# A change to a kernel

A Trainium2 kernel in Tile. Each change is traced through the code before it is run; then its result is given, and at the end why.

## The inputs

From the reference program:

~~~python
D_MODEL = 1024
BATCH = 1
SEQ = 256
DEPTH = 2
N_HEADS = 16
HEAD_DIM = D_MODEL // N_HEADS
ROPE_DIM = HEAD_DIM // 4
ROPE_THETA = 500000.0
ATTN_SCALE = HEAD_DIM ** -0.5
DILATED_PAIRS = ((128, 1), (512, 4), (2048, 16))
N_DIL = len(DILATED_PAIRS)
BAND_BLOCK = 128
MOBA_BLOCK = 256
MOBA_TOPK = 3
MOBA_QCHUNK = 128
D_FF = 2816
CONV_WIDTH = 3
RMS_EPS = 1e-6
N_LAYERS_A = (DEPTH + 1) // 2
N_LAYERS_B = DEPTH // 2
kernel_name = "hybrid_dilated_moba_convffn"
_drawn_inputs = setup_inputs
def setup_inputs(seed: int = 0) -> dict:
    key = jax.random.key(seed)
    ks = jax.random.split(key, 16)
    hd_all = N_HEADS * HEAD_DIM
    def w(k, shape, fan_in):
        return jax.random.normal(k, shape, jnp.float32) * fan_in ** -0.5
    def gain(k, shape):
        return 1.0 + 0.1 * jax.random.normal(k, shape, jnp.float32)
    return {
        'x': jax.random.normal(ks[0], (BATCH, SEQ, D_MODEL), jnp.float32),
        'attn_norm': gain(ks[1], (DEPTH, D_MODEL)),
        'a_w_qkv': w(ks[2], (N_LAYERS_A, D_MODEL, 3 * N_DIL * hd_all), D_MODEL),
        'a_q_norm': gain(ks[3], (N_LAYERS_A, N_DIL, HEAD_DIM)),
        'a_k_norm': gain(ks[4], (N_LAYERS_A, N_DIL, HEAD_DIM)),
        'a_w_o': w(ks[5], (N_LAYERS_A, hd_all, D_MODEL), hd_all),
        'b_w_qkv': w(ks[6], (N_LAYERS_B, D_MODEL, 3 * hd_all), D_MODEL),
        'b_q_norm': gain(ks[7], (N_LAYERS_B, HEAD_DIM)),
        'b_k_norm': gain(ks[8], (N_LAYERS_B, HEAD_DIM)),
        'b_w_o': w(ks[9], (N_LAYERS_B, hd_all, D_MODEL), hd_all),
        'ffn_norm': gain(ks[10], (DEPTH, D_MODEL)),
        'ffn_w_up': w(ks[11], (DEPTH, D_MODEL, 2 * D_FF), D_MODEL),
        'ffn_conv_w': w(ks[12], (DEPTH, CONV_WIDTH, 2 * D_FF), CONV_WIDTH),
        'ffn_conv_b': 0.01 * jax.random.normal(ks[13], (DEPTH, 2 * D_FF), jnp.float32),
        'ffn_w_down': w(ks[14], (DEPTH, D_FF, D_MODEL), D_FF),
    }
def setup_inputs(seed=0):
    import zlib
    import numpy as np
    out = dict(_drawn_inputs(seed))
    spreads = {}
    factors = {'a_q_norm': 2.836,
     'a_k_norm': 2.823,
     'b_q_norm': 3.488,
     'b_k_norm': 3.897,
     'ffn_conv_b': 5.261}
    for name, (base, spread) in spreads.items():
        noise = np.random.default_rng([zlib.crc32(name.encode()), seed]).standard_normal(out[name].shape)
        drawn = base * np.exp(spread * noise) if base else spread * noise
        out[name] = __import__('jax').numpy.asarray(drawn.astype(out[name].dtype))
    for name, factor in factors.items():
        out[name] = (out[name] * factor).astype(out[name].dtype)
    return out
~~~

## The kernel

This version passes the check below.

~~~python
from contextlib import ExitStack
import numpy as np
import concourse.bass as bass
import concourse.tile as tile
from concourse import mybir
from concourse.masks import make_identity
from concourse._compat import with_exitstack
F32 = mybir.dt.float32
F32R = mybir.dt.float32r
I32 = mybir.dt.int32
AF = mybir.ActivationFunctionType
ALU = mybir.AluOpType
AX = mybir.AxisListType
P = 128
D = 1024
S = 256
NH = 16
HD = 64
NG = 3
DFF = 2816
NFB = DFF // P
PK = 8 + 128 + 128 + 2 * 8 * NFB
EPS = 1e-6
HS = 4
SW = HS * HD
NSEC = NH // HS
NEG = -1.0e30
PAIRS = ((128, 1), (512, 4), (2048, 16))
RAW, WB, QB, TB, AHEAD = 4, 8, 5, 6, 5
WARM = 9
FINE = 4
PUMPS = (0, 0, 2, 2, 1, 1, 1, 1, 1)
SPARE = {152 + 3 * i + 2 for i in range(6)}
OUT_UNITS = ((0, 0), (0, 1), (1, 0), (1, 1), (0, 2), (1, 2), (0, 3), (1, 3))
OUT_ORDER = (((1, 0, 0, 1), (1, 1, 0, 1), (2, 0, 2, 3), (0, 1, 2), (1, 0, 4, 5), (0, 0, 6), (0, 0, 7), (0, 1, 3), (1, 1, 4),
              (1, 1, 5), (0, 1, 6), (0, 1, 7)),
             tuple((1, 0, u) for u in range(8)) + tuple((int(u < 6), 1, u) for u in range(8)))
def r32(ap):
    return ap.bitcast(F32)
class Stream:
    def __init__(self, nc, pool, srcs, spare):
        self.nc, self.pool, self.srcs, self.spare = nc, pool, srcs, spare
        self.raw, self.parts = [], []
        self.taken = self.free = self.done = 0
        self.gone = set()
    def load(self, n=RAW):
        while len(self.raw) < min(len(self.srcs), self.done + n):
            src = self.srcs[len(self.raw)]
            t = self.pool.tile(list(src.shape), F32, name="raw", bufs=RAW)
            if len(src.shape) > 3 and src.shape[2] > 1:
                for i in range(src.shape[1]):
                    self.nc.sync.dma_start(t[:, i], src[:, i])
            else:
                self.nc.sync.dma_start(t, src)
            self.raw.append(t)
    @staticmethod
    def pieces(i):
        return (slice(0, 1), slice(1, 2)) if i < FINE else (slice(None),)
    def start(self, n=1):
        for _ in range(n):
            if len(self.parts) < min(len(self.srcs), self.free + WB):
                raw = self.raw[len(self.parts)]
                hi = self.pool.tile(list(raw.shape), F32R, name="whi", bufs=WB)
                lo = self.pool.tile(list(raw.shape), F32R, name="wlo", bufs=WB)
                for i in self.pieces(len(self.parts)):
                    self.nc.scalar.activation(hi[:, i], raw[:, i], AF.Copy)
                self.parts.append((hi, lo))
    def finish(self, n=WB):
        while self.done < len(self.parts) and n > 0:
            n -= 1
            hi, lo = self.parts[self.done]
            e = self.nc.gpsimd if self.done in self.spare else self.nc.vector
            for i in self.pieces(self.done):
                e.tensor_sub(lo[:, i], self.raw[self.done][:, i], r32(hi[:, i]))
            self.done += 1
            self.load()
    def pump(self, n=1):
        self.start(n)
        self.finish()
    def take(self, n):
        while len(self.parts) < self.taken + n:
            k = len(self.parts)
            self.pump()
            assert len(self.parts) > k
        self.taken += n
        return [(i, *self.parts[i]) for i in range(self.taken - n, self.taken)]
    def release(self, *units):
        self.gone.update(u[0] for u in units)
        while self.free in self.gone:
            self.free += 1
@with_exitstack
def trunk_kernel(ctx, tc, x, a_w_qkv, a_w_o, b_w_qkv, b_w_o, ffn_norm, ffn_w_up, ffn_w_down, gains, pack, mask_a, mask_b,
                 x_t, out):
    nc = tc.nc
    cp = ctx.enter_context(tc.tile_pool(name="cp", bufs=1))
    wp = ctx.enter_context(tc.tile_pool(name="wp", bufs=1))
    bp = ctx.enter_context(tc.tile_pool(name="bp", bufs=1))
    sp = ctx.enter_context(tc.tile_pool(name="sp", bufs=1))
    ps = ctx.enter_context(tc.tile_pool(name="ps", bufs=1, space=bass.MemoryType.PSUM))
    ctx.enter_context(tc.manual_schedule())
    def qkv_cols(w, k0, nk, c0, n, stride):
        row = w.shape[1]
        return bass.AP(tensor=w.tensor, offset=w.offset + k0 * P * row + c0,
                       ap=[[row, P], [P * row, nk], [stride, n], [1, SW]])
    def qkv_units(w, ng):
        h3 = ng * NH * HD
        for sec in range(NSEC):
            for g in range(ng):
                c0 = g * NH * HD + sec * SW
                yield from (qkv_cols(w, 2 * u, 2, c0, 2, h3) for u in range(4))
            c0 = 2 * h3 + sec * SW
            if ng == 3:
                yield from (qkv_cols(w, 2 * u, 2, c0, 2, NH * HD) for u in range(4))
                c0 += 2 * NH * HD
            yield from (qkv_cols(w, 4 * u, 4, c0, 1, SW) for u in range(2))
    def out_units(w):
        wv = w.rearrange("(k p) n -> p k n", p=P)
        for n, u in OUT_UNITS:
            yield wv[:, 2 * u:2 * u + 2, n * 512:(n + 1) * 512]
    NPAIR = NFB // 2
    NT = 3
    DOWNS = {f: (2 * f - 4, 2 * f - 3) for f in range(2, NPAIR - NT + 2)}
    def ffn_units(l):
        wu = ffn_w_up[l].rearrange("(k p) n -> p k n", p=P)
        wd = ffn_w_down[l].rearrange("(b p) n -> p b n", p=P)
        for f in range(NPAIR):
            for j in range(2):
                c0 = j * DFF + f * 2 * P
                yield from (wu[:, 4 * h:4 * h + 4, c0:c0 + 2 * P] for h in range(2))
            yield from (wd[:, b, :] for b in DOWNS.get(f, ()))
        for b in range(NFB - 2 * NT, NFB):
            yield wd[:, b, :]
    ws = Stream(nc, wp, [u for l, (q, ng, o) in enumerate(((a_w_qkv[0], NG, a_w_o[0]), (b_w_qkv[0], 1, b_w_o[0])))
                         for it in (qkv_units(q, ng), out_units(o), ffn_units(l)) for u in it], SPARE)
    now = [0]
    first, pre, mid, post = {}, {}, {}, {}
    def at(table, dt, fn, *args):
        table.setdefault(now[0] + dt, []).append((fn, args))
    def turn(fn, pump=2):
        t = now[0]
        ws.start(min(pump, 1 if len(ws.parts) - ws.taken >= AHEAD else 2))
        for f, a in first.pop(t, ()):
            f(*a)
        ws.finish(1)
        for f, a in pre.pop(t, ()):
            f(*a)
        ws.finish()
        if fn is not None:
            fn()
        for f, a in post.pop(t, ()):
            f(*a)
        now[0] += 1
    xr = cp.tile([P, 2, D], F32, name="xr")
    def gain_row(l):
        g = cp.tile([P, D], F32, name="gain", bufs=1)
        nc.gpsimd.dma_start(g, ffn_norm[l:l + 1, :].to_broadcast([P, D]))
        return g
    def load_T(c, h):
        nc.sync.dma_start(x_T[c][:, h * 512:(h + 1) * 512], x_t[:, c, h * 512:(h + 1) * 512])
    gn = cp.tile([P, 2, 8], F32, name="gn")
    nc.sync.dma_start(gn, gains.rearrange("p (l k) -> p l k", l=2))
    x_T = [xr[:, c, :] for c in range(2)]
    load_T(0, 0)
    ident = cp.tile([P, P], F32, name="ident")
    make_identity(nc, ident)
    ones = cp.tile([P, 1], F32, name="ones")
    nc.gpsimd.memset(ones, 1.0)
    ws.load(2)
    load_T(1, 0)
    load_T(0, 1)
    ws.load(3)
    load_T(1, 1)
    ws.load(4)
    pk = cp.tile([P, PK], F32, name="pk")
    nc.sync.dma_start(pk, pack)
    mA = cp.tile([P, 768], F32, name="mA")
    mB = cp.tile([P, 384], F32, name="mB")
    gcol = pk[:, 0:8].rearrange("p (j g) -> p j g", j=2)
    tabs = [pk[:, 8 + 64 * l:72 + 64 * l].rearrange("p (c j d) -> p c j d", c=2, j=2) for l in range(2)]
    gbf = pk[:, 136:264].rearrange("p (m d) -> p m d", d=16)
    cwT = [pk[:, 264 + l * 176:440 + l * 176] for l in range(2)]
    CG = cp.tile([P, 2, 4, 2, 16], F32, name="CG")
    SG = cp.tile([P, 2, 4, 2, 16], F32, name="SG")
    gqk = cp.tile([P, 4], F32, name="gqk")
    def gain_tables():
        for tab, m0, m1 in ((tabs[0], 0, 6), (tabs[1], 6, 8)):
            for c in range(2):
                n = m1 - m0
                g = gbf[:, m0:m1]
                o = CG[:, c].rearrange("p g j d -> p (g j) d")[:, m0:m1]
                nc.gpsimd.tensor_mul(o, tab[:, c, 0:1, :].to_broadcast([P, n, 16]), g)
                o = SG[:, c].rearrange("p g j d -> p (g j) d")[:, m0:m1]
                nc.gpsimd.tensor_mul(o[:, :, 0:8], tab[:, c, 1:2, 0:8].to_broadcast([P, n, 8]), g[:, :, 8:16])
                nc.gpsimd.tensor_mul(o[:, :, 8:16], tab[:, c, 1:2, 8:16].to_broadcast([P, n, 8]), g[:, :, 0:8])
        nc.gpsimd.tensor_mul(gqk, gcol[:, 0, :], gcol[:, 1, :])
        nc.gpsimd.memset(gqk[0:16, :], 1.0)
        nc.gpsimd.memset(gqk[64:80, :], 1.0)
    MAGIC = 1597463007.0
    def rsqrt_pool(ssq, scale, keep=None):
        e = nc.gpsimd
        n = ssq.shape[-1]
        def new(name, dt=F32):
            return sp.tile([P, 2 * HS], dt, name=name, bufs=2)[:, 0:n]
        v = new("rs_v")
        e.tensor_scalar(v, ssq, scale, EPS, op0=ALU.mult, op1=ALU.add)
        yi = new("rs_y", I32)
        e.tensor_scalar(yi, v.bitcast(I32), -0.5, MAGIC, op0=ALU.mult, op1=ALU.add)
        y = yi.bitcast(F32)
        for cubic in (True, False):
            t, s = new("rs_t"), new("rs_s")
            y2 = new("rs_y2") if cubic or keep is None else keep
            e.tensor_mul(t, y, y)
            e.tensor_mul(t, t, v)
            if cubic:
                e.tensor_scalar(s, t, 0.375, -1.25, op0=ALU.mult, op1=ALU.add)
                e.tensor_mul(s, s, t)
                e.tensor_scalar(s, s, 1.875, None, op0=ALU.add)
            else:
                e.tensor_scalar(s, t, -0.5, 1.5, op0=ALU.mult, op1=ALU.add)
            e.tensor_mul(y2, s, y)
            y = y2
        return y
    def rsqrt_rows(acc, scale):
        w = sp.tile([P, 4], F32, name="rn_v", bufs=2)
        nc.vector.tensor_scalar(w[:, 0:1], acc[:, 0:1], 64 * scale, 64 * EPS, op0=ALU.mult, op1=ALU.add)
        nc.vector.scalar_tensor_tensor(w[:, 1:2], acc[:, 1:2], 64 * scale, w[:, 0:1], op0=ALU.mult, op1=ALU.add)
        yi = sp.tile([P, 1], I32, name="rn_i", bufs=2)
        nc.vector.tensor_scalar(yi, w[:, 1:2].bitcast(I32), -0.5, MAGIC - 2.0 ** 31, op0=ALU.mult, op1=ALU.add)
        nc.vector.tensor_scalar_mul(w[:, 2:3], w[:, 1:2], 0.25)
        nc.vector.tensor_scalar_mul(w[:, 3:4], w[:, 1:2], 0.0625)
        y = yi.bitcast(F32)
        for i in range(3):
            t = sp.tile([P, 1], F32, name="rn_t", bufs=2)
            nc.vector.scalar_tensor_tensor(t, y, w[:, i + 1:i + 2], y, op0=ALU.mult, op1=ALU.mult)
            y2 = sp.tile([P, 1], F32, name="rn_y" if i < 2 else "rn_r", bufs=2 if i < 2 else 4)
            nc.vector.scalar_tensor_tensor(y2, t, -3.0, y, op0=ALU.add, op1=ALU.mult)
            y = y2
        return y
    class Norm:
        def __init__(self, dst, c):
            self.dst, self.c = dst, c
            self.acc = sp.tile([P, 2], F32, name="nacc", bufs=2)
        def square(self, h):
            junk = sp.tile([P, 512], F32, name="sq", bufs=2)
            nc.scalar.activation(junk, xr[:, self.c, h * 512:(h + 1) * 512], AF.Square,
                                 accum_out=self.acc[:, h:h + 1])
        def flip(self, src, name="acc", bufs=3):
            t = ps.tile([P, 512], F32, name=name, bufs=bufs)
            for k in range(4):
                nc.tensor.transpose(t[:, k * P:(k + 1) * P], src[:, k * P:(k + 1) * P], ident)
            return t
    class FullNorm(Norm):
        def __init__(self, dst, c, gain):
            super().__init__(dst, c)
            self.gain = gain
        def scale(self):
            r = rsqrt_rows(self.acc, 1.0 / D)
            self.xn = []
            for h in range(2):
                xn = bp.tile([P, 512], F32, name="qk", bufs=4)
                sl = slice(h * 512, (h + 1) * 512)
                nc.vector.scalar_tensor_tensor(xn, xr[:, self.c, sl], r, self.gain[:, sl], op0=ALU.mult, op1=ALU.mult)
                self.xn.append(xn)
        def transpose(self, h):
            split_T(self.dst, h * 4, 4, self.c, self.flip(self.xn[h]))
    class LateNorm(Norm):
        def __init__(self, dst, c, gain):
            super().__init__(dst, c)
            self.gain = gain
        def scale(self, pool=False):
            if pool:
                s = sp.tile([P, 1], F32, name="rn_s", bufs=2)
                nc.gpsimd.tensor_add(s, self.acc[:, 0:1], self.acc[:, 1:2])
                self.r = rsqrt_pool(s, 1.0 / D, sp.tile([P, 1], F32, name="rn_r", bufs=4))
            else:
                self.r = rsqrt_rows(self.acc, 1.0 / D)
        def transpose(self, h):
            xg = bp.tile([P, 512], F32, name="qk", bufs=4)
            self.mult(h * 4, 4, self.flip(xr[:, self.c, h * 512:(h + 1) * 512], ("S", "PT")[self.c], 2), xg)
            split_T(self.dst, h * 4, 4, self.c, xg)
        def mult(self, k0, nk, t, xg):
            g = self.gain[:, k0:k0 + nk, None].to_broadcast([P, nk, P])
            nc.vector.tensor_mul(xg.rearrange("p (k t) -> p k t", t=P), t.rearrange("p (k t) -> p k t", t=P), g)
    class FirstNorm(LateNorm):
        def __init__(self, dst, c, gain, src, ssq):
            super().__init__(dst, c, gain)
            self.src, self.acc = src, ssq
            self.xg, self.sq = [], []
        def gained(self, h, n=1):
            xg = bp.tile([P, 768], F32, name=("sm", "pT")[self.c], bufs=2)
            self.xg.append(xg)
            for i in range(n):
                w = 512 // n
                self.mult(h * 4 + i * 4 // n, 4 // n, self.src[:, h * 512 + i * w:h * 512 + (i + 1) * w],
                          xg[:, i * w:(i + 1) * w])
        def split(self, k, nk):
            o = k % 4 * P
            split_T(self.dst, k, nk, self.c, self.xg[k // 4][:, o:o + nk * P])
        def square(self, h):
            sq = sp.tile([P, 512], F32, name="sq", bufs=2)
            nc.scalar.activation(sq, self.src[:, h * 512:(h + 1) * 512], AF.Square)
            self.sq.append(sq)
        def sums(self, h):
            for k in range(4):
                nc.tensor.matmul(self.acc, self.sq[h][:, k * P:(k + 1) * P], ones, start=(h == 0 and k == 0),
                                 stop=(h == 1 and k == 3))
    def split_T(dst, k0, nk, c, src_ps, spread=False):
        if spread:
            d = dst[:, k0:k0 + nk].rearrange("p k j (i a c) -> p j c k a i", a=2, c=2)[:, :, c]
            hi, lo = d[:, 0], d[:, 1]
            s = src_ps[:, 0:nk * P].rearrange("p (k a i) -> p k a i", a=2, i=64)
        else:
            cs = slice(c * P, (c + 1) * P)
            hi, lo = dst[:, k0:k0 + nk, 0, cs], dst[:, k0:k0 + nk, 1, cs]
            s = src_ps[:, 0:nk * P].rearrange("p (k t) -> p k t", t=P)
        nc.scalar.activation(hi, s, AF.Copy)
        nc.vector.tensor_sub(lo, s, r32(hi))
    def new_T():
        return cp.tile([P, 8, 2, S], F32R, name="xT", bufs=2)
    def new_acc():
        return ps.tile([P, 512], F32, name="acc", bufs=3)
    def mm3(acc, T, k, c, hi, lo, first, last):
        cs = slice(c * P, (c + 1) * P)
        nc.tensor.matmul(acc, T[:, k, 0, cs], hi, start=first, stop=False)
        nc.tensor.matmul(acc, T[:, k, 1, cs], hi, start=False, stop=False)
        nc.tensor.matmul(acc, T[:, k, 0, cs], lo, start=False, stop=last)
    def attention(xT, norms, ng, g0, mask):
        dil = ng == 3
        moff = 3 * P if dil else P
        aT = new_T()
        def product(n, done):
            nk = 4 // n
            nu = 8 // nk
            box = {}
            def part(c, u):
                def go():
                    if c == 0:
                        box[u] = ws.take(2)
                    if u == 0:
                        box["acc", c] = new_acc()
                    for i, (_, hi, lo) in enumerate(box[u]):
                        if i == 1:
                            for f, a in mid.pop(now[0], ()):
                                f(*a)
                        for kk in range(nk):
                            k = (u + i) * nk + kk
                            mm3(box["acc", c][:, 0:n * SW], xT, k, c, hi[:, kk].rearrange("p j n -> p (j n)"),
                                lo[:, kk].rearrange("p j n -> p (j n)"), k == 0, k == 7)
                    if c == 1:
                        ws.release(*box[u])
                    if u + 2 == nu:
                        done(c, box["acc", c])
                return go
            for c in range(2):
                for u in range(0, nu, 2):
                    yield part(c, u)
        def qk_block(g, res):
            res.append(None)
            def done(c, acc):
                qk = bp.tile([P, 512], F32, name="qk", bufs=4)
                late = norms[c].r if now[0] < 4 else None
                r = norms[c].r if late is None else 1.0
                nc.scalar.activation(qk, acc, AF.Copy, scale=r)
                sq = sp.tile([P, 512], F32, name="sq", bufs=2)
                nc.scalar.activation(sq, acc, AF.Square, scale=r)
                at(first, 1, head_sums, c, qk, sq, late)
            def head_sums(c, qk, sq, late):
                ssq = sp.tile([P, 8], F32, name="qssq", bufs=2)
                nc.vector.tensor_reduce(ssq, sq.rearrange("p (h d) -> p h d", d=HD), axis=AX.X, op=ALU.add)
                if late is not None:
                    for _ in range(2):
                        nc.gpsimd.tensor_scalar_mul(ssq, ssq, late)
                rs = rsqrt_pool(ssq, 1.0 / HD)
                if late is not None:
                    nc.gpsimd.tensor_scalar_mul(rs, rs, late)
                at(pre, 1, rotate, c, qk, rs)
            def rotate(c, qk, rs):
                t3 = qk.rearrange("p (h d) -> p h d", d=HD)
                nc.vector.tensor_mul(t3, t3, rs[:, :, None].to_broadcast([P, 8, HD]))
                t4 = qk.rearrange("p (j h d) -> p j h d", j=2, d=HD)
                ra = sp.tile([P, 2, HS, 16], F32, name="ra", bufs=1)
                rb = sp.tile([P, 2, HS, 16], F32, name="rb", bufs=1)
                cg = CG[:, c, g0 + g]
                sg = SG[:, c, g0 + g]
                nc.vector.tensor_mul(ra, t4[:, :, :, 0:16], cg[:, :, None, :].to_broadcast([P, 2, HS, 16]))
                for lo_, hi_ in ((0, 8), (8, 0)):
                    nc.vector.tensor_mul(rb[:, :, :, lo_:lo_ + 8], t4[:, :, :, hi_:hi_ + 8],
                                         sg[:, :, None, lo_:lo_ + 8].to_broadcast([P, 2, HS, 8]))
                nc.vector.tensor_add(t4[:, :, :, 0:16], ra, rb)
                at(post, 1, transpose, c, qk)
            def transpose(c, qk):
                if c == 0:
                    if dil and g > 0:
                        res[g] = [bp.tile([P, 2, 2, P], F32R, name="t0", bufs=TB) for _ in range(2)]
                    elif dil:
                        res[g] = [bp.tile([P, 2, 2, S], F32R, name="kT", bufs=QB) for _ in range(2)]
                    else:
                        res[g] = (bp.tile([P, 2, 2, P], F32R, name="t0", bufs=TB),
                                  bp.tile([P, 2, 2, P], F32R, name="t0", bufs=TB),
                                  bp.tile([P, 2, 2, S], F32R, name="kT", bufs=QB))
                tp = new_acc()
                for i in range(4):
                    nc.tensor.transpose(tp[:, i * P:(i + 1) * P], qk[:, i * P:(i + 1) * P], ident)
                q = tp[:, 0:2 * P].rearrange("p (r t) -> p r t", r=2)
                k = tp[:, 2 * P:4 * P].rearrange("p (r t) -> p r t", r=2)
                gk = gqk[:, g0 + g:g0 + g + 1]
                cs = slice(c * P, (c + 1) * P)
                copies, subs = [], []
                def plain(t0):
                    copies.extend(((r32(t0[:, 0]), q, 1.0), (r32(t0[:, 1]), k, gk)))
                def split(hi, lo, src, scale):
                    copies.append((hi, src, 1.0 if scale is None else scale))
                    subs.append((hi, lo, src, scale))
                if dil and g > 0:
                    plain(res[g][c])
                elif dil:
                    qT, kT = res[g]
                    split(kT[:, :, 0, cs], kT[:, :, 1, cs], k, gk)
                    split(qT[:, :, 0, cs], qT[:, :, 1, cs], q, None)
                else:
                    t0, q1, kT = res[g]
                    split(kT[:, :, 0, cs], kT[:, :, 1, cs], k, gk)
                    if c == 0:
                        plain(t0)
                    else:
                        split(q1[:, 0], q1[:, 1], q, None)
                for o, src, scale in copies:
                    nc.scalar.activation(o, src, AF.Copy, scale=scale)
                at(first, 1, second_parts, subs)
            def second_parts(subs):
                for hi, lo, src, scale in subs:
                    if scale is None:
                        nc.vector.tensor_sub(lo, src, r32(hi))
                    else:
                        nc.vector.scalar_tensor_tensor(lo, src, scale, r32(hi), op0=ALU.mult, op1=ALU.subtract)
            yield from product(2, done)
        def v_block(n, res):
            def done(c, acc):
                rt = norms[c].r
                if n == 2 or not dil:
                    res[c] = [bp.tile([P, SW], F32, name="v1", bufs=4)]
                    nc.scalar.activation(res[c][0], acc[:, 0:SW], AF.Copy, scale=rt)
                if n == 2:
                    t = bp.tile([P, 2, SW], F32, name="v2", bufs=3)
                    res[c].append(t)
                    for a in range(2):
                        r = slice(a * 64, (a + 1) * 64)
                        nc.scalar.activation(t[r, a], acc[r, SW:2 * SW], AF.Copy, scale=rt[r])
                elif dil:
                    t = res[c][1]
                    for a in range(2):
                        r = slice(a * 64, (a + 1) * 64)
                        nc.scalar.activation(t[64 - a * 64:128 - a * 64, a], acc[r, 0:SW], AF.Copy, scale=rt[r])
            yield from product(n, done)
        O = {}
        def step_A(sec, c, heads, qkT, v):
            S2 = [ps.tile([P, 512], F32, name="S", bufs=2) for _ in range(2)]
            n = 3 * P if dil else (c + 1) * P
            cs = slice(c * P, (c + 1) * P)
            parts = ((0, 0), (1, 0), (0, 1))
            for i in range(0, len(heads), 2):
                two = [(S2[h % 2], i // 2 * n, slice(h % 2 * HD, h % 2 * HD + HD), h // 2) for h in heads[i:i + 2]]
                if not dil and c == 0:
                    t0 = qkT[0][0]
                    for s2, o, rows, pr in two:
                        nc.tensor.matmul(s2[:, o:o + n], r32(t0[rows, 0, pr]), r32(t0[rows, 1, pr]),
                                         start=True, stop=True)
                    continue
                for a, b in parts:
                    for s2, o, rows, pr in two:
                        q = qkT[0][0][rows, pr, a, cs] if dil else qkT[0][1][rows, a, pr]
                        k = qkT[0][-1][rows, pr, b]
                        nc.tensor.matmul(s2[:, o:o + S], q, k, start=(a + b == 0), stop=(b == 1))
                if dil:
                    for a in range(2):
                        r = slice(a * 64, (a + 1) * 64)
                        for j in range(2):
                            t = qkT[1 + (a + j) % 2][c]
                            for s2, o, rows, pr in two:
                                oj = o + S + j * 64
                                nc.tensor.matmul(s2[r, oj:oj + 64], r32(t[rows, 0, pr, r]), r32(t[rows, 1, pr, r]),
                                                 start=True, stop=True)
            at(first, 1, step_E, sec, c, heads, v, S2, n)
        def step_E(sec, c, heads, v, S2, n):
            den = sp.tile([P, 4], F32, name="den", bufs=2)
            sm = bp.tile([P, 768], F32, name="sm", bufs=2)
            mx = sp.tile([P, 4], F32, name="mx", bufs=2)
            nb_ = sp.tile([P, 4], F32, name="nbias", bufs=2)
            for i, h in enumerate(heads):
                sl = slice(i * n, (i + 1) * n)
                o = i // 2 * n
                nc.vector.tensor_tensor_reduce(
                    out=sm[:, sl], in0=S2[h % 2][:, o:o + n], in1=mask[:, c * moff:c * moff + n], op0=ALU.add,
                    op1=ALU.max, scale=1.0, scalar=-3.0e38, accum_out=mx[:, i:i + 1])
                nc.vector.tensor_scalar_mul(nb_[:, i:i + 1], mx[:, i:i + 1], -(HD ** -0.5))
                nc.scalar.activation(sm[:, sl], sm[:, sl], AF.Exp, bias=nb_[:, i:i + 1], scale=HD ** -0.5,
                                     accum_out=den[:, i:i + 1])
            at(first, 1, step_R, heads, sm, den, n)
            at(post, 1 if dil or sec < NSEC - 1 else 2, step_T, sec, c, heads, v, sm, n)
        def step_R(heads, sm, den, n):
            rd = sp.tile([P, 4], F32, name="rd", bufs=2)
            nc.vector.reciprocal(rd[:, 0:len(heads)], den[:, 0:len(heads)])
            for i in range(len(heads)):
                sl = slice(i * n, (i + 1) * n)
                nc.vector.tensor_scalar(sm[:, sl], sm[:, sl], rd[:, i:i + 1], None, op0=ALU.mult)
        def step_T(sec, c, heads, v, sm, n):
            tot = n * len(heads)
            Tp = [ps.tile([P, 512], F32, name="PT", bufs=2) for _ in range((tot + 511) // 512)]
            for b in range(tot // P):
                o = b % 4 * P
                nc.tensor.transpose(Tp[b // 4][:, o:o + P], sm[:, b * P:(b + 1) * P], ident)
            at(pre, 1, step_V, sec, c, heads, v, Tp, tot)
        def step_V(sec, c, heads, v, Tp, tot):
            pT = bp.tile([P, 768], F32, name="pT", bufs=2)
            for i, t in enumerate(Tp):
                w = min(512, tot - i * 512)
                nc.scalar.activation(pT[:, i * 512:i * 512 + w], t[:, 0:w], AF.Copy)
            at(post, 1, step_C, sec, c, heads, v, pT)
        def step_C(sec, c, heads, v, pT):
            if heads[0] == 0:
                O[sec, c] = ps.tile([P, 512], F32, name="O", bufs=1)
            nblk = 3 if dil else c + 1
            for i in range(0, len(heads), 2):
                blocks = [(b, slice(0, P), v[b][0]) for b in range(2 if dil else nblk)]
                if dil:
                    blocks[1:1] = [(2, slice(a * 64, a * 64 + 64), v[c][1][:, a]) for a in range(2)]
                for n, (b, q, vb) in enumerate(blocks):
                    for j, h in enumerate(heads[i:i + 2]):
                        o, p = h // 2 * P, ((i + j) * nblk + b) * P
                        nc.tensor.matmul(O[sec, c][j * HD:(j + 1) * HD, o + q.start:o + q.stop],
                                         vb[:, h * HD:(h + 1) * HD], pT[:, p + q.start:p + q.stop],
                                         start=(n == 0), stop=(n == len(blocks) - 1))
            if heads[-1] == HS - 1:
                at(first, 1, split_T, aT, sec * 2, 2, c, O[sec, c], dil)
        if dil:
            plan = [(13, 0, (0, 1)), (17, 0, (2, 3)), (22, 1, (0, 1)), (26, 1, (2, 3))]
            last = [(13, 0, (0, 1)), (14, 0, (2, 3)), (15, 1, (0, 1)), (16, 1, (2, 3))]
        else:
            plan = [(5, 0, (0, 1, 2, 3)), (7, 1, (0, 1)), (9, 1, (2, 3))]
            last = [(5, 0, (0, 1, 2, 3)), (9, 1, (0, 1)), (11, 1, (2, 3))]
        pumps = PUMPS if dil else (2, 0, 0, 2, 1, 2)
        for sec in range(NSEC):
            qk, v = [], [None, None]
            for s, c, heads in (plan if sec < NSEC - 1 else last):
                at(post, s + (1 if sec == 0 and ng == 1 and c == 1 else 0), step_A, sec, c, heads, qk, v)
            gens = [qk_block(g, qk) for g in range(ng)] + ([v_block(2, v)] if ng == 3 else []) + [v_block(1, v)]
            fns = [fn for gen in gens for fn in gen]
            if sec == 0:
                fns[0:5] = [fns[i] for i in ((0, 2, 1, 3, 4) if dil else (0, 1, 4, 2, 3))]
            for i, fn in enumerate(fns):
                turn(fn, pumps[i] if sec == 0 and i < len(pumps) else 2)
        return aT
    def out_proj(l, aT, dst):
        gain = gain_row(l)
        acc, units = {}, {}
        norms = [FullNorm(dst, c, gain) for c in range(2)]
        def piece(c, *idx):
            def go():
                for n, u in idx:
                    if c == 0:
                        units[n, u] = ws.take(1)[0]
                    _, hi, lo = units[n, u]
                    if u == 0:
                        acc[c, n] = ps.tile([P, 512], F32, name="acc" if c == 0 else "S", bufs=3 - c)
                    for kk in range(2):
                        k = 2 * u + kk
                        mm3(acc[c, n], aT, k, c, hi[:, kk], lo[:, kk], k == 0, k == 7)
                    if c == 1:
                        ws.release(units[n, u])
                    if u == 3:
                        sl = xr[:, c, n * 512:(n + 1) * 512]
                        nc.vector.tensor_add(sl, acc[c, n], sl)
                        norms[c].square(n)
                        if n == 1:
                            norms[c].scale()
                            if c == 0:
                                at(post, 3, norms[c].transpose, 0)
                                at(post, 3, norms[c].transpose, 1)
            return go
        for pump, c, *us in OUT_ORDER[l]:
            turn(piece(c, *(OUT_UNITS[u] for u in us)), pump)
        at(mid, 1, norms[1].transpose, 0)
        at(post, 1, norms[1].transpose, 1)
    def ffn(xT, l, end):
        cw = cwT[l]
        dacc = []
        acts, dw = {}, {}
        st0 = [{"acc": ps.tile([P, 512], F32, name="PT", bufs=2)} for _ in range(2)]
        box = {}
        def first_up(c, j):
            def go():
                if c == 0:
                    box[j] = ws.take(2)
                if j == 0:
                    box["acc"] = new_acc()
                acc = box["acc"]
                for k in range(8):
                    if k == 4:
                        for f, a in mid.pop(now[0], ()):
                            f(*a)
                    _, hi, lo = box[j][k // 4]
                    mm3(acc[:, j * S:(j + 1) * S], xT, k, c, hi[:, k % 4], lo[:, k % 4], k == 0, k == 7)
                if c == 1:
                    ws.release(*box[j])
                if j == 1:
                    u = bp.tile([P, 512], F32, name="qk", bufs=4)
                    nc.scalar.activation(u, acc, AF.Copy)
                    at(post, 1, flip, c, u)
            return go
        def flip(c, u):
            for j in range(2):
                for e in range(2):
                    o = e * S + c * P
                    nc.tensor.transpose(st0[j]["acc"][:, o:o + P], u[:, j * S + e * P:j * S + e * P + P], ident)
            if c == 1:
                for j in range(2):
                    st0[j]["t"] = bp.tile([P, 512], F32, name="qk", bufs=4)
                    at(pre, 1 + 2 * j, conv, 0, j, st0[j])
        def up(f, j, e, st):
            def go():
                if e == 0:
                    st["u"], st["acc"] = ws.take(2), new_acc()
                    st["t"] = bp.tile([P, 512], F32, name="qk", bufs=4)
                o = st["acc"][:, e * S:(e + 1) * S]
                for k in range(8):
                    _, hi, lo = st["u"][k // 4]
                    es = slice(e * P, (e + 1) * P)
                    nc.tensor.matmul(o, hi[:, k % 4, es], xT[:, k, 0], start=(k == 0), stop=False)
                    nc.tensor.matmul(o, hi[:, k % 4, es], xT[:, k, 1], start=False, stop=False)
                    nc.tensor.matmul(o, lo[:, k % 4, es], xT[:, k, 0], start=False, stop=(k == 7))
                if e == 1:
                    ws.release(*st["u"])
                    at(first if f == NPAIR - 1 and j else pre, 1, conv, f, j, st)
            return go
        def conv(f, j, st):
            t = st["t"]
            us = [st["acc"][:, e * S:(e + 1) * S] for e in range(2)]
            ts = [t[:, e * S:(e + 1) * S] for e in range(2)]
            bs = [j * NFB + 2 * f + e for e in range(2)]
            for u, o, b in zip(us, ts, bs):
                nc.scalar.activation(o, u, AF.Identity, bias=cw[:, 132 + b:133 + b], scale=cw[:, 88 + b:89 + b])
            for d, first_tap in ((1, 44), (2, 0)):
                for u, o, b in zip(us, ts, bs):
                    nc.vector.scalar_tensor_tensor(o[:, d:S], u[:, 0:S - d], cw[:, first_tap + b:first_tap + b + 1],
                                                   o[:, d:S], op0=ALU.mult, op1=ALU.add)
            if j == 0:
                nc.scalar.activation(st["t"], st["t"], AF.Silu)
                acts[f] = st["t"]
            else:
                g = acts[f]
                nc.vector.tensor_mul(g, g, st["t"])
                ah = bp.tile([P, 2, 512], F32R, name="kT", bufs=QB)
                nc.scalar.activation(ah[:, 0], g, AF.Copy)
                nc.vector.tensor_sub(ah[:, 1], g, r32(ah[:, 0]))
                acts[f] = ah
        def down(b, c, ns=(0, 1)):
            f, e = divmod(b, 2)
            cs = slice(e * S + c * P, e * S + (c + 1) * P)
            if not dacc:
                dacc.extend([ps.tile([P, 512], F32, name=t, bufs=2) for _ in range(2)] for t in ("S", "PT"))
            if b not in dw:
                dw[b] = ws.take(1)[0]
            _, hi, lo = dw[b]
            for n in ns:
                o = dacc[c][n]
                sl = slice(n * 512, (n + 1) * 512)
                nc.tensor.matmul(o, acts[f][:, 0, cs], hi[:, sl], start=(b == 0), stop=False)
                nc.tensor.matmul(o, acts[f][:, 1, cs], hi[:, sl], start=False, stop=False)
                nc.tensor.matmul(o, acts[f][:, 0, cs], lo[:, sl], start=False, stop=(b == NFB - 1))
            if c == 1 and ns[-1] == 1:
                ws.release(dw[b])
        def downs(b):
            def go():
                for c in range(2):
                    down(b, c)
            return go
        for c in range(2):
            for j in range(2):
                turn(first_up(c, j), 2 * c)
        for f in range(1, NPAIR):
            for j in range(2):
                st = {}
                for e in range(2):
                    turn(up(f, j, e, st), 1 if f == 1 and (j, e) != (1, 0) else 2)
                    if j == 1 and f in DOWNS:
                        turn(downs(DOWNS[f][e]))
        rest = list(range(NFB - 2 * NT, NFB))
        def tail(c, bs, ns):
            def go():
                for b in bs:
                    down(b, c, ns)
                if bs[-1] == NFB - 1:
                    for n in ns:
                        sl = slice(n * 512, (n + 1) * 512)
                        nc.vector.tensor_add(xr[:, c, sl], dacc[c][n], xr[:, c, sl])
                        end(c, n)
            return go
        for pump, c, b, *ns in ((1, 0, 0, 0, 1), (1, 0, 2, 0, 1), (0, 1, 0, 0, 1), (2, 0, 4, 0), (1, 0, 4, 1),
                                (0, 1, 2, 0, 1), (0, 1, 4, 0), (0, 1, 4, 1)):
            turn(tail(c, rest[b:b + 2], ns), pump)
    xT = new_T()
    ssq = ps.tile([P, 512], F32, name="O", bufs=1)
    norms = [FirstNorm(xT, c, gn[:, 0], x_T[c], ssq[:, c:c + 1]) for c in range(2)]
    def ready(n):
        for h in range(2):
            n.transpose(h)
    def unit():
        ws.start(1)
        ws.finish(1)
    def factors():
        s = sp.tile([P, 2], F32, name="rn_s", bufs=2)
        nc.scalar.activation(s, ssq[:, 0:2], AF.Copy)
        r = rsqrt_pool(s, 1.0 / D, sp.tile([P, 2], F32, name="rn_r2", bufs=1))
        for c in range(2):
            norms[c].r = r[:, c:c + 1]
    warm = ps.tile([P, 512], F32, name="PT", bufs=2)
    nc.scalar.activation(sp.tile([P, 512], F32, name="sq", bufs=2)[:, 0:P], ident, AF.Copy)
    for i in range(WARM):
        nc.tensor.matmul(warm[:, 0:P], ident, ident, start=True, stop=True)
    norms[0].gained(0, 2)
    norms[0].split(0, 2)
    unit()
    norms[0].split(2, 2)
    unit()
    norms[1].gained(0)
    norms[1].split(0, 4)
    for h in range(2):
        norms[0].square(h)
    def second_halves():
        norms[0].gained(1)
        norms[0].split(4, 4)
        unit()
        for h in range(2):
            norms[0].sums(h)
            norms[1].square(h)
        norms[1].gained(1)
        norms[1].split(4, 4)
        unit()
    def last_sums():
        for h in range(2):
            norms[1].sums(h)
        factors()
    at(mid, 1, second_halves)
    at(post, 1, last_sums)
    at(post, 0, gain_tables)
    at(post, 6, nc.gpsimd.dma_start, mA, mask_a)
    at(post, 20, nc.gpsimd.dma_start, mB, mask_b)
    aT = attention(xT, norms, NG, 0, mA)
    for c in range(2):
        nc.gpsimd.dma_start(xr[:, c, :], x[0, c * P:(c + 1) * P, :])
    xT = new_T()
    out_proj(0, aT, xT)
    xT2 = new_T()
    norms2 = [LateNorm(xT2, c, gn[:, 1]) for c in range(2)]
    def end0(c, n):
        norms2[c].square(n)
        if n == 1:
            norms2[c].scale(True)
            if c == 0:
                at(post, 1, ready, norms2[0])
    ffn(xT, 0, end0)
    at(pre, 2, ready, norms2[1])
    aT = attention(xT2, norms2, 1, 3, mB)
    xT = new_T()
    out_proj(1, aT, xT)
    def end1(c, n):
        sl = slice(n * 512, (n + 1) * 512)
        nc.sync.dma_start(out[0, c * P:(c + 1) * P, sl], xr[:, c, sl])
    ffn(xT, 1, end1)
_INS = ["x", "a_w_qkv", "a_w_o", "b_w_qkv", "b_w_o", "ffn_norm", "ffn_w_up", "ffn_w_down"]
def _transposed(x):
    return x[0][_classes()].reshape(2, P, 8, P).transpose(3, 0, 2, 1).reshape(P, 2, 8 * P)
def _gains(norm):
    return norm.reshape(-1, P).T
def _rope():
    f = np.float32
    inv = f(500000.0) ** (-np.arange(0, 16, 2, dtype=f) / f(16))
    ang = np.arange(S, dtype=f)[:, None] * inv.astype(f)[None, :]
    cos, sin = np.cos(ang).astype(f), np.sin(ang).astype(f)
    return np.stack([np.concatenate([cos, cos], 1), np.concatenate([-sin, sin], 1)], 1)
def _pack(a_q_norm, a_k_norm, b_q_norm, b_k_norm, ffn_conv_w, ffn_conv_b):
    g = np.stack([np.concatenate([a_q_norm[0], b_q_norm]), np.concatenate([a_k_norm[0], b_k_norm])])
    col = np.tile(g.transpose(2, 0, 1).reshape(HD, 8), (2, 1))
    rope = _rope().reshape(S, 32)
    tab = [r.reshape(2, P, 32).transpose(1, 0, 2).reshape(P, 64) for r in (rope[_classes()], rope)]
    rows = np.broadcast_to(g[:, :, 0:16].transpose(1, 0, 2).reshape(1, 128), (P, 128))
    taps = np.concatenate([ffn_conv_w, ffn_conv_b[:, None]], 1).reshape(2, 4 * 2 * NFB, P)
    return np.concatenate([col, *tab, rows, taps[0].T, taps[1].T], 1)
def _classes():
    return np.concatenate([np.arange(r, S, 4) for r in (0, 2, 1, 3)])
def _constants():
    f = np.float32
    t = np.arange(S)[:, None]
    s = np.arange(S)[None, :]
    d = t - s
    ms = [np.where((d >= 0) & (d % dil == 0) & (d <= w), f(0), f(NEG)).astype(f) for w, dil in PAIRS]
    o = _classes()
    mask_a = []
    for c in range(2):
        q = o[c * P:(c + 1) * P]
        mask_a.append(ms[0][q][:, o])
        A, B = q[:64], q[64:]
        mask_a.append(np.block([[ms[1][A][:, A], ms[2][A][:, A]], [ms[2][B][:, B], ms[1][B][:, B]]]))
    mask_a = np.concatenate(mask_a, 1)
    caus = np.where(d >= 0, f(0), f(NEG)).astype(f)
    mask_b = np.concatenate([caus[:P, :P], caus[P:, :]], 1)
    return {"mask_a": mask_a, "mask_b": mask_b}
def kernel(**inputs):
    import concourse.bacc as _bacc
    from concourse.bass_utils import run_bass_kernel_spmd as _run
    nc = _bacc.Bacc("TRN2", target_bir_lowering=False, num_devices=1)
    arrays, args = {}, []
    inputs = {k: np.asarray(v) for k, v in inputs.items()}
    small = ("a_q_norm", "a_k_norm", "b_q_norm", "b_k_norm", "ffn_conv_w", "ffn_conv_b")
    more = {"gains": _gains(inputs["attn_norm"]), "pack": _pack(*(inputs[k] for k in small)), **_constants(), "x_t": _transposed(inputs["x"])}
    for name in _INS + list(more):
        a = np.ascontiguousarray(more[name] if name in more else inputs[name])
        arrays[f"in_{name}_dram"] = a
        args.append(nc.dram_tensor(f"in_{name}_dram", a.shape, mybir.dt.from_np(a.dtype), kind="ExternalInput").ap())
    args.append(nc.dram_tensor("out_0_dram", (1, S, D), F32, kind="ExternalOutput").ap())
    with tile.TileContext(nc) as tc:
        trunk_kernel(tc, *args)
    r = _run(nc, [arrays], core_ids=[0])
    return r.results[0]["out_0_dram"]
~~~

## The check

Each version is built for the chip and then run in the instruction-level simulator with its race detector on. The run must end, and the outputs must be finite and agree with the reference within bounds. A version can fail by a data race, a semaphore race, a deadlock, NaN or inf, wrong values, a read of memory that it has not written, or a refusal by the build. The simulator fills memory that was never written with NaN and refuses most reads of bytes that still belong to an earlier tile. Tile gives a tile its slot at its first write; tiles of one tag take their slots in the order in which the code first writes them, while other ready work may be reordered; a deadlock over slots is found when the kernel is built. The race detector takes semaphore waits and drains, with what follows from them, as order. Queue order serves between TensorE's matmuls and transposes, except in the row-tile case below; on another engine it does not order a compute instruction's write after an earlier compute instruction's read, whatever the distance. It also counts as data races, when nothing orders them, two engines on one PSUM bank and 32-partition quadrant, reads included; two matmuls from different row tiles of one tiling mode into one bank and quadrant; and two Pool instructions in which different Q7 cores both read or both write the same 16 partitions, the cores being counted from each operand's start partition. A wait on an engine's compute instruction covers its earlier compute instructions. Most reads of SBUF or PSUM bytes last written under another tensor's name are refused, padding included.

## Change 1, to the kernel above

~~~diff
--- before.py
+++ after.py
@@ -196,8 +196,7 @@
         nc.gpsimd.memset(gqk[0:16, :], 1.0)
         nc.gpsimd.memset(gqk[64:80, :], 1.0)
     MAGIC = 1597463007.0
-    def rsqrt_pool(ssq, scale, keep=None):
-        e = nc.gpsimd
+    def rsqrt_pool(ssq, scale, keep=None, e=nc.gpsimd):
         n = ssq.shape[-1]
         def new(name, dt=F32):
             return sp.tile([P, 2 * HS], dt, name=name, bufs=2)[:, 0:n]
@@ -241,7 +240,7 @@
             self.dst, self.c = dst, c
             self.acc = sp.tile([P, 2], F32, name="nacc", bufs=2)
         def square(self, h):
-            junk = sp.tile([P, 512], F32, name="sq", bufs=2)
+            junk = sp.tile([P, 512], F32, name="sq", bufs=4)
             nc.scalar.activation(junk, xr[:, self.c, h * 512:(h + 1) * 512], AF.Square,
                                  accum_out=self.acc[:, h:h + 1])
         def flip(self, src, name="acc", bufs=3):
@@ -297,13 +296,16 @@
             o = k % 4 * P
             split_T(self.dst, k, nk, self.c, self.xg[k // 4][:, o:o + nk * P])
         def square(self, h):
-            sq = sp.tile([P, 512], F32, name="sq", bufs=2)
+            sq = sp.tile([P, 512], F32, name="sq", bufs=4)
             nc.scalar.activation(sq, self.src[:, h * 512:(h + 1) * 512], AF.Square)
             self.sq.append(sq)
-        def sums(self, h):
-            for k in range(4):
-                nc.tensor.matmul(self.acc, self.sq[h][:, k * P:(k + 1) * P], ones, start=(h == 0 and k == 0),
-                                 stop=(h == 1 and k == 3))
+            if h == 1:
+                a, b = self.sq
+                nc.gpsimd.tensor_add(a, a, b)
+                nc.gpsimd.tensor_add(b[:, 0:256], a[:, 0:256], a[:, 256:512])
+        def sums(self):
+            for k in range(2):
+                nc.tensor.matmul(self.acc, self.sq[1][:, k * P:(k + 1) * P], ones, start=(k == 0), stop=(k == 1))
     def split_T(dst, k0, nk, c, src_ps, spread=False):
         if spread:
             d = dst[:, k0:k0 + nk].rearrange("p k j (i a c) -> p j c k a i", a=2, c=2)[:, :, c]
@@ -361,18 +363,19 @@
                 late = norms[c].r if now[0] < 4 else None
                 r = norms[c].r if late is None else 1.0
                 nc.scalar.activation(qk, acc, AF.Copy, scale=r)
-                sq = sp.tile([P, 512], F32, name="sq", bufs=2)
+                sq = sp.tile([P, 512], F32, name="sq", bufs=4)
                 nc.scalar.activation(sq, acc, AF.Square, scale=r)
                 at(first, 1, head_sums, c, qk, sq, late)
             def head_sums(c, qk, sq, late):
                 ssq = sp.tile([P, 8], F32, name="qssq", bufs=2)
+                e = nc.vector if late is not None and c else nc.gpsimd
                 nc.vector.tensor_reduce(ssq, sq.rearrange("p (h d) -> p h d", d=HD), axis=AX.X, op=ALU.add)
                 if late is not None:
                     for _ in range(2):
-                        nc.gpsimd.tensor_scalar_mul(ssq, ssq, late)
-                rs = rsqrt_pool(ssq, 1.0 / HD)
+                        e.tensor_scalar_mul(ssq, ssq, late)
+                rs = rsqrt_pool(ssq, 1.0 / HD, e=e)
                 if late is not None:
-                    nc.gpsimd.tensor_scalar_mul(rs, rs, late)
+                    e.tensor_scalar_mul(rs, rs, late)
                 at(pre, 1, rotate, c, qk, rs)
             def rotate(c, qk, rs):
                 t3 = qk.rearrange("p (h d) -> p h d", d=HD)
@@ -714,7 +717,7 @@
         for c in range(2):
             norms[c].r = r[:, c:c + 1]
     warm = ps.tile([P, 512], F32, name="PT", bufs=2)
-    nc.scalar.activation(sp.tile([P, 512], F32, name="sq", bufs=2)[:, 0:P], ident, AF.Copy)
+    nc.scalar.activation(sp.tile([P, 512], F32, name="sq", bufs=4)[:, 0:P], ident, AF.Copy)
     for i in range(WARM):
         nc.tensor.matmul(warm[:, 0:P], ident, ident, start=True, stop=True)
     norms[0].gained(0, 2)
@@ -731,17 +734,16 @@
         norms[0].split(4, 4)
         unit()
         for h in range(2):
-            norms[0].sums(h)
             norms[1].square(h)
         norms[1].gained(1)
         norms[1].split(4, 4)
         unit()
     def last_sums():
-        for h in range(2):
-            norms[1].sums(h)
+        for c in range(2):
+            norms[c].sums()
         factors()
     at(mid, 1, second_halves)
-    at(post, 1, last_sums)
+    at(mid, 2, last_sums)
     at(post, 0, gain_tables)
     at(post, 6, nc.gpsimd.dma_start, mA, mask_a)
     at(post, 20, nc.gpsimd.dma_start, mB, mask_b)
~~~

### Trace

1. The diff, hunk by hunk.
- `rsqrt_pool` takes its engine as `e=nc.gpsimd`. Tags `rs_v`, `rs_y`, `rs_t`, `rs_s`, `rs_y2` keep `bufs=2`.
- Tag `sq` goes from 2 to 4 slots at four places: `Norm.square`, `FirstNorm.square`, `done` and the warm-up copy.
- `FirstNorm.square` adds two Pool adds when `h == 1`. `sums` now does two matmuls per chunk into `ssq[:, c:c+1]` (tag `O`).
- `head_sums` uses VectorE for chunk 1 when `late` is set.
- `norms[0].sums` leaves `second_halves`. `last_sums` sums both chunks and moves from `post` of turn 1 to `mid` of turn 2.

2. Space. `sq` grows by 2 x 2048 = 4096 bytes per partition. With 32-byte rounding, `cp` holds 54816 (two `xT` of 16384, `xr` 8192, `gain` 4096, `mA` 3072, `pk` 2464, `mB` 1536, `CG` and `SG` 2048, small ones 640). `wp` holds 20 x 4096 = 81920. `bp` holds 8192 + 12288 + 20480 + 4096 + 6144 + 6144 + 6144 = 63488. `sp` held 6304 and now holds 10400. The total is 210624, against about 208 KiB = 212992 in the Trainium skill's SBUF page. It fits with about 2,200 bytes to spare.

3. Arithmetic of the sums. `a` becomes blocks 0+4, 1+5, 2+6, 3+7. `b[:, 0:256]` becomes `a[:, 0:256]` plus `a[:, 256:512]`, so its two 128-column blocks together hold all eight. `sums` contracts `self.sq[1]`, which is `b`, over partitions with `ones`, for k = 0 and 1. The same total results. The matmul reads only columns 0 to 255, all written. Both Pool operands lie in SBUF and start at partition 0, so each Q7 core keeps its own partitions.

4. PSUM flags. Chunk 0 runs start and stop in column 0, then chunk 1 in column 1. Chunk 1's start clears the bank's bits but not its data, and chunk 0 has no matmul left. `factors` copies both columns afterwards on ScalarE, a dependency Tile tracks. This closes.

5. Is `.r` set before use? In section 0 the functions run in order 0, 2, 1, 3, 4: turn 0 is (c0, u0), turn 1 (c1, u0), turn 2 (c0, u2), turn 3 (c1, u2). In turn 2, `if i == 1` pops `mid[2]`, so `last_sums` runs and `factors` sets `norms[c].r`; `done(0, ...)` follows the loop. The attribute is there in time.

6. `sq` slots. First writes go: warm-up, c0 h0, c0 h1, c1 h0, c1 h1 (the warm-up's slot), then the `done` tiles. The sixth needs c0 h0, whose last reader is the second Pool add. The seventh can take c0 h1, last read by `sums` earlier in turn 2, or c1 h0, last read by chunk 1's second Pool add. ScalarE waits only on work ahead of it here. Pool's adds for chunk 1 stand behind `gain_tables`, which waits on the `pk` DMA, issued after four raw loads that need no slot. No cycle arises.

7. Operands on VectorE. `tensor_scalar(yi, v.bitcast(I32), -0.5, MAGIC, ...)` has the same form as the one in `rsqrt_rows`; `late` is a `[P, 1]` float32 column. The seed is positive and the iterations are the Pool ones. Two SBUF inputs all start at partition 0, so the VectorE quadrant hazard does not arise. All legal.

8. Slots of `rs_y2` in the moved call. Two tiles are allocated per call when `keep` is None: the cubic result and the returned `rs`. `factors` passes `keep`, so it takes one, #1. `head_sums(0)` takes #2 and #3, the latter being chunk 0's `rs`. `head_sums(1)` takes #4 and #5. With two slots, #4 takes the slot of #2, and #5 needs a slot while #3 and #4 hold them. `e.tensor_mul(y2, s, y)` writes #5 and reads #4 in the same instruction, so #4 cannot yet be free. #5 must therefore wait for the last reader of #3.

9. Who is that reader? `rotate`: `nc.vector.tensor_mul(t3, t3, rs[:, :, None]...)`. When is it issued? `done(0)` in turn 2 puts `head_sums(0)` in `first` of turn 3, which puts `rotate(0)` in `pre` of turn 4. `done(1)` in turn 3 puts `head_sums(1)` in `first` of turn 4. In `turn`, `first` runs before `pre`. So `head_sums(1)` comes ahead of `rotate(0)` in the code.

10. Does the order matter? Before the change, #5's writer was on Pool: Pool stalled while VectorE went on to `rotate(0)`, which needs only #3 and `qk`, and the slot came free. After it, `late` is set in turn 3 (`now[0] < 4`) and c is 1, so `e` is VectorE. #5's write and `rotate(0)` then share VectorE, with the write first. The write waits for `rotate(0)`'s read, and that read stands behind the write. That is a cycle over a slot, if VectorE's order is kept as written.

11. Is it kept? `ctx.enter_context(tc.manual_schedule())` wraps the body, and the `first`/`pre`/`mid`/`post` tables exist to set each engine's order by hand. A scheduler free to reorder could hoist `rotate(0)`, since its inputs are ready. The definition of `manual_schedule` is not printed, so this escape is not excluded, only unlikely. The Trainium skill calls VectorE's queue strict FIFO, so the chip itself cannot hoist it.

12. Other turns. From turn 4 on, the two chunks of a block finish two turns apart: `head_sums` at t+1 and `rotate` at t+2, ahead of the next `head_sums` at t+3. `late` is None there and the chain stays on Pool. The clash is confined to turn 4.

13. Weighing. Sums, flags, space and `sq` lifetimes hold. The standing fault is the fifth `rs_y2` tile, whose VectorE write awaits a later VectorE read. The forecast is a slot deadlock found at the build, with the remaining chance resting on the scheduler reordering.

Verdict before the run: it deadlocks (chance of passing: 17 in 100).

### Result

The version deadlocked.

~~~text
DeadlockException: Deadlock detected!
Tile raw_370 (needed by I-371, InstDMACopy from kernel.py::52) is waiting for a slot of tag 'raw' (without tag= or offset=, a tile's tag is its name) of pool 'wp' (bufs=4); all of that tag's slots are held by raw_237, raw_241, raw_318, raw_322.
Tile rs_y2_363 (needed by I-367, InstTensorTensor from kernel.py::219) is waiting for a slot of tag 'rs_y2' (without tag= or offset=, a tile's tag is its name) of pool 'sp' (bufs=2); all of that tag's slots are held by rs_y2_311, rs_y2_354.
If the tiles on a line above must be live at the same time, raise bufs= for their tag or give some of them another tag.
  line 823, in kernel: with tile.TileContext(nc) as tc:
~~~

## Trying a fix

Steps 8 to 10 found it: rs_y2_363 is the fifth tile, likely rs_y2_311 the third and rs_y2_354 the fourth; raw_370 is likely a follower, since its holders await VectorE work. Tag rs_y2 needs a third slot, which keeps chunk 1's chain on VectorE.

~~~diff
--- before.py
+++ after.py
@@ -200,5 +200,5 @@
         n = ssq.shape[-1]
         def new(name, dt=F32):
-            return sp.tile([P, 2 * HS], dt, name=name, bufs=2)[:, 0:n]
+            return sp.tile([P, 2 * HS], dt, name=name, bufs=3 if name == "rs_y2" else 2)[:, 0:n]
         v = new("rs_v")
         e.tensor_scalar(v, ssq, scale, EPS, op0=ALU.mult, op1=ALU.add)
~~~

With three slots, the fifth tile can take the second's, whose last reader is on Pool, while the third waits for rotate(0). VectorE then reaches rotate(0). The other tags of rsqrt_pool die inside their call. Space grows by 32 bytes, leaving about 2,200 by the trace's count. A later fault hidden by the deadlock, such as a race or a wrong space total, is the remaining risk. Chance of passing: 88 in 100.

The patched version passed the check.

The run confirms that one more `rs_y2` slot ends the deadlock and that no race, wrong value or space fault shows behind it; the patched version was not run on a chip. That `raw_370` follows from the same cycle fits its line vanishing with the other. The patch cures the fault for the check: it breaks the cycle, gives up 32 bytes per partition, and leaves the change, chunk 1's VectorE chain included, whole.

## Why change 1 failed

The rule is Tile's slot rule: a tile's first write waits for the last use of the tile whose slot it takes, so under `manual_schedule()` that use must not stand behind the write, either later on the writer's own engine or through waits on other engines. Here it was a read issued later on the same engine. Before the change the waiting write stood on Pool, and VectorE could go on to `rotate`.

On a chip. The build stops while the instructions are being ordered, so no program exists and nothing reaches a chip.

The trace in hindsight. The forecast was right; steps 8 to 10 decided it.

Step 12 is false in "the two chunks of a block finish two turns apart". In section 0 of the second layer the order `(0, 1, 4, 2, 3)` puts `done(0)` at the second turn and `done(1)` at the fifth, three apart. Its conclusion stands, since a wider gap still lets `rotate` come first, and the patched version passed.

Step 10 is too narrow in "which needs only #3 and `qk`". That holds for the first product in `rotate(0)`, but later ones also read `CG` and `SG`. Pool writes those in `gain_tables`, ahead of the stalled write, so the conclusion stands.

Step 11 rested on the unprinted `manual_schedule`; the failing build settles that the read was not hoisted. The sum in step 2 recounts to 210624 bytes, and the patched version makes it 210656. The trace did not foresee the `raw` line.

To carry over. When a helper that allocates from a small tag moves to another engine, count that tag's tiles across calls and find the last use of the tile whose slot each new write takes. If, with the order kept as written, that use stands behind the write, later on the same engine or through waits across engines, the build deadlocks.
